# A change to a kernel

A Trainium2 kernel in raw Bass. Each change is traced through the code before it is run; then its result is given, and at the end why.

## The inputs

From the reference program:

~~~python
D_MODEL = 1024
BATCH = 1
SEQ = 1024
DEPTH = 1
DEC_BATCH = 8
DEC_SEQ = 1
PAST_LEN = 8192
PAGE_SIZE = 128
EPS = 1e-6
Q_BLOCK = 128
MLA_HEADS = 8
MLA_NOPE = 64
MLA_ROPE = 32
MLA_V = 64
Q_LORA = 256
KV_LORA = 128
ROPE_BASE = 10000.0
MLA_SCALE = (MLA_NOPE + MLA_ROPE) ** -0.5
DSA_HEADS = 8
DSA_HEAD_DIM = 64
DSA_SCALE = DSA_HEAD_DIM ** -0.5
IDX_HEADS = 8
IDX_DIM = 64
IDX_TOPK_MAX = 256
REL_BUCKETS = 32
REL_MAX_DIST = 128
N_EXPERTS = 64
TOP_K = 6
N_GROUPS = 8
TOPK_GROUPS = 4
D_EXPERT = 256
D_SHARED = 256
ROUTED_SCALE = 2.5
EXPERT_BLOCK = 128
MLA_OUT = MLA_HEADS * MLA_V
DSA_OUT = DSA_HEADS * DSA_HEAD_DIM
MIX_WIDTH = MLA_OUT + DSA_OUT
IN_SIZES = (Q_LORA, KV_LORA, MLA_ROPE, DSA_OUT, DSA_OUT, DSA_OUT, IDX_HEADS * IDX_DIM, IDX_DIM, IDX_HEADS)
D_IN = Q_LORA + KV_LORA + MLA_ROPE + 3 * DSA_OUT + IDX_HEADS * IDX_DIM + IDX_DIM + IDX_HEADS
kernel_name = 'hymba_mla_dsa_moe_adaln_step'
~~~

The reference program's inputs, by name, type and shape:

~~~text
x_prompt: float32 [1, 1024, 1024]
x_sample: float32 [8, 1, 1024]
cache_mla_latent: float32 [1, 640, 128, 128]
cache_mla_krope: float32 [1, 640, 128, 32]
cache_dsa_k: float32 [1, 640, 128, 8, 64]
cache_dsa_v: float32 [1, 640, 128, 8, 64]
cache_idx_k: float32 [1, 640, 128, 64]
page_table: int32 [8, 64]
c_prompt: float32 [1, 1024]
c_sample: float32 [8, 1024]
rel_bias: float32 [32, 8]
w_ada: float32 [1, 1024, 6144]
b_ada: float32 [1, 6144]
g_attn_norm: float32 [1, 1024]
w_in: float32 [1, 1024, 2536]
g_q_lora: float32 [1, 256]
w_q_up: float32 [1, 256, 768]
g_kv_lora: float32 [1, 128]
w_kv_up: float32 [1, 128, 1024]
g_mla_qn: float32 [1, 64]
g_mla_qr: float32 [1, 32]
g_mla_kn: float32 [1, 64]
g_mla_kr: float32 [1, 32]
g_dsa_q: float32 [1, 64]
g_dsa_k: float32 [1, 64]
w_out: float32 [1, 1024, 1024]
g_ffn_norm: float32 [1, 1024]
w_router: float32 [1, 1024, 64]
b_router: float32 [1, 64]
w_e_gu: float32 [1, 64, 1024, 512]
w_e_down: float32 [1, 64, 256, 1024]
w_s_gu: float32 [1, 1024, 512]
w_s_down: float32 [1, 256, 1024]
~~~

## The kernel

This version passes the check below. Parts that the changes do not touch are left out, as marked.

~~~python
import math
from contextlib import ExitStack
import numpy as np
import concourse.bass as bass
from concourse import mybir
F32 = mybir.dt.float32
I32 = mybir.dt.int32
U32 = mybir.dt.uint32
BF16 = mybir.dt.bfloat16
ALU = mybir.AluOpType
ACT = mybir.ActivationFunctionType
AX = mybir.AxisListType
RMAX = bass.bass_isa.ReduceOp.max
P = 128
D = 1024
KD = D // P
# ... lines 17 to 28 left out
NE, TK, NG, TKG, DE = 64, 6, 8, 4, 256
# ... lines 30 to 46 left out
def shape_constants():
    c = {}
    i, j = np.arange(P)[:, None], np.arange(P)[None, :]
    c["ident"] = (i == j)
# ... lines 51 to 115 left out
def build(nc, T):
    root = ExitStack()
    with root:
# ... lines 119 to 124 left out
        def alloc(ctx):
            def sb(name, shape, dt=F32):
                return ctx.enter_context(nc.sbuf_tensor(stage_name[0] + name, shape, dt))
            def ps(name, dt=F32):
                return ctx.enter_context(nc.psum_tensor(stage_name[0] + name, [P, 512], dt))
            return sb, ps
# ... lines 131 to 182 left out
def stage_ada(nc, T, G, sem, sb, ps):
# ... lines 184 to 195 left out
    pt, pg, pm, pb = ps("pt"), ps("pg"), [ps(f"pm{i}") for i in range(NB3)], [ps(f"pb{i}") for i in range(NB3)]
# ... lines 197 to 199 left out
    with nc.Block() as block:
# ... lines 201 to 232 left out
        def _(pe):
            pe.wait_ge(s_k, 16)
            pe.wait_ge(s_sc, 2)
            for k in range(KD):
                m = pe.transpose(pt[:, k * NC9:(k + 1) * NC9], sc[:, k * P:(k + 1) * P], c("ident")[0:NC9, 0:NC9])
            m.then_inc(s_cT, 1)
            pe.transpose(pg[:, 0:2 * KD], gr[:, :], c("ident")[0:2 * KD, 0:2 * KD]).then_inc(s_gt, 1)
# ... lines 240 to 248 left out
            for b in range(NB3):
                pe.wait_ge(s_mod, b + 1)
                for z in range(4):
                    m = pe.transpose(pb[b][:, z * P:(z + 1) * P], mod[:, b, z * P:(z + 1) * P], c("ident"))
# ... lines 253 to 284 left out
def stage_in(nc, T, G, sem, sb, ps):
    c = G["c"]
    NTT = NT + 1
# ... lines 288 to 310 left out
    pt = [ps("pt0"), ps("pt1")]
    pp = [ps("pp0"), ps("pp1")]
    pq, pk, pv = [ps("mq0"), ps("mq1")], ps("mk"), ps("mv")
    pA = pv
# ... lines 315 to 322 left out
    with nc.Block() as block:
# ... lines 324 to 377 left out
        def _(act):
            def norm_x(t):
# ... lines 380 to 389 left out
                act.activation(xn[t % 2][0:R, :], x[0:R, :], ACT.Copy, scale=st[0:R, 2, t:t + 1]).then_inc(s_xn, 1)
# ... lines 391 to 396 left out
            def take(t, g):
# ... lines 398 to 403 left out
                if order[t] < NT:
                    act.activation(pr[t % 3][:, a:b], pp[(5 * t + g) % 2][:, 0:b - a], ACT.Copy).then_inc(s_e, 1)
                elif g < 4:
                    act.activation(pr[t % 3][0:NS, a:b], pp[5 * t % 2][32 * g:32 * g + NS, :], ACT.Copy).then_inc(s_e, 1)
                else:
                    for j in range(4):
                        m = act.activation(pr[t % 3][0:NS, a + j * rest:a + (j + 1) * rest], pp[(5 * t + 1) % 2][32 * j:32 * j + NS, 0:rest], ACT.Copy)
# ... lines 411 to 414 left out
            for step in range(NTT + 2):
# ... lines 416 to 421 left out
                if t >= 0:
                    if t:
                        act.wait_ge(s_rd, t)
                    for b in range(8):
                        act.wait_ge(s_tT, 8 * t + b + 1)
                        if b < 4:
                            act.activation(tq[0:QK, 4 * b:4 * b + 4, :], pt[b % 2][0:QK, :].rearrange("p (a q) -> p a q", a=4),
                                           ACT.Copy).then_inc(s_te, 1)
                        else:
                            m = 4 if b < 7 else 1
                            act.activation(td[:, 4 * (b - 4):4 * (b - 4) + m, :], pt[b % 2][:, 0:m * P].rearrange("p (a q) -> p a q", a=m),
                                           ACT.Copy).then_inc(s_te, 1)
# ... lines 434 to 437 left out
                if 0 <= t < NTT:
# ... lines 439 to 441 left out
                    act.activation(vm[t % 2][0:R_[t], :], pv[0:R_[t], :], ACT.Copy).then_inc(s_vc, 1)
# ... lines 443 to 449 left out
        def _(pe):
            def turn_h(t):
# ... lines 452 to 459 left out
                for k in range(KD):
                    m = pe.transpose(pt[k // 4][:, (k % 4) * P:(k % 4) * P + R], xn[t % 2][0:R, k * P:(k + 1) * P],
                                     c("ident")[0:R, 0:R])
# ... lines 463 to 492 left out
            def turn_operands(t):
# ... lines 494 to 502 left out
                for b, srcs in enumerate(bank):
                    if 8 * t + b >= 2:
                        pe.wait_ge(s_te, 8 * t + b - 1)
                    for a, src in enumerate(srcs):
                        m = pe.transpose(pt[b % 2][0:src.shape[1], a * P:a * P + R], src, c("ident")[0:R, 0:R])
                    m.then_inc(s_tT, 1)
            def low_rank_turn(t):
# ... lines 510 to 512 left out
                I = c("ident")[0:R, 0:R]
# ... lines 514 to 516 left out
                for k in range(2):
                    pe.transpose(pA[:, k * P:k * P + R], ql[0:R, k * P:(k + 1) * P], I)
                pe.transpose(pA[:, 256:256 + R], ckv[t % 2][0:R, :], I).then_inc(s_ckT, 1)
# ... lines 520 to 545 left out
        def _(dve):
# ... lines 547 to 554 left out
            def norm(parts, src, cnt, w, R):
                s3 = sq[0:R, 0:cnt * w].rearrange("p (c w) -> p c w", c=cnt)
                link(dve.tensor_tensor(s3, src, src, ALU.mult))
                dve.tensor_reduce(r16[0:R, 0, 0:cnt], s3, AX.X, ALU.add).then_inc(s_root, 1)
# ... lines 559 to 596 left out
            def mix(t):
# ... lines 598 to 614 left out
                go(dve.tensor_copy(qlT[:, :, 0:R], pA[:, 0:256].rearrange("p (k r) -> p k r", k=2)[:, :, 0:R]))
                link(dve.tensor_copy(ckvT[:, 0:R], pA[:, 256:256 + R]))
# ... lines 617 to 641 left out
def stage_prompt(nc, T, G, sem, sb, ps):
# ... lines 643 to 661 left out
def prompt_scores(nc, T, G, sem, sb, ps, U, W, FIRST, widths, at):
# ... lines 663 to 671 left out
    pS = [[[ps(f"iS{i}{a}{b}") for b in range(2)] for a in range(2)] for i in range(2)]
    s_k, s_wi, s_q, s_s, s_r, s_a, s_v, s_rel, s_bd, s_bv, s_bo, s_bt = (
        sem("ix_" + n) for n in ("k", "wi", "q", "s", "relu", "acc", "v", "rel", "biasd", "biasv", "biaso", "biast"))
    with nc.Block() as block:
# ... lines 676 to 713 left out
        def _(act):
# ... lines 715 to 726 left out
            act.activation(vb[:, :], pS[0][0][0][0:H, 0:384], ACT.Copy).then_inc(s_bv, 1)
# ... lines 728 to 753 left out
def attend(nc, T, G, sem, sb, ps, U, thr, FIRST, widths, at):
# ... lines 755 to 763 left out
    S = [[sb(f"S{i}{a}", [P, SEQ]) for a in range(2)] for i in range(2)]
# ... lines 765 to 786 left out
    pS = [[ps(f"aS{a}{b}") for b in range(2)] for a in range(2)]
    pT = [ps("aT0"), ps("aT1")]
    pO = [ps("aO0"), ps("aO1")]
# ... lines 790 to 810 left out
    with nc.Block() as block:
# ... lines 812 to 871 left out
        def _(pe):
# ... lines 873 to 892 left out
            def turn(n):
                for x in range(gfirst[n], gfirst[n + 1]):
# ... lines 895 to 898 left out
                    for b in range(cnt):
                        m = pe.transpose(pT[x % 2][:, b * P:(b + 1) * P], S[n % 2][a][:, (b0 + b) * P:(b0 + b + 1) * P], c("ident"))
                    m.then_inc(s_T, 1)
            def inverse_sums(n):
# ... lines 903 to 905 left out
                for b in range(2):
                    m = pe.matmul(pO[(n + 1) % 2][64 * b:64 * b + 64, P:2 * P], rs[:, n % 2, b:b + 1].to_broadcast([P, 64]), c("ident"), start=True, stop=True)
                m.then_inc(s_inv, 1)
            def pv(n):
# ... lines 910 to 941 left out
                elif n == TURN:
                    pe.wait_ge(s_zi, 32)
                    for a in range(2):
                        m = pe.transpose(pO[0][:, 384 + 16 * a:400 + 16 * a], zld[a], c("ident")[0:16, 0:16])
# ... lines 946 to 954 left out
        def evac(eng, n, dve):
            for x in range(gfirst[n], gfirst[n + 1]):
                if on_dve[x] == dve:
# ... lines 958 to 964 left out
                    else:
                        eng.activation(dst, pT[x % 2][:, 0:cnt * P], ACT.Copy).then_inc(s_eva, 1)
        @block.scalar
        def _(act):
# ... lines 969 to 983 left out
            def take_inverse(n):
# ... lines 985 to 987 left out
                act.activation(RB[n % 2][:, :], pO[(n + 1) % 2][:, P:2 * P], ACT.Copy).then_inc(s_inve, 1)
# ... lines 989 to 996 left out
        def _(dve):
# ... lines 998 to 1016 left out
            def scale_and_max(n):
# ... lines 1018 to 1024 left out
                for a in range(2):
# ... lines 1026 to 1040 left out
                    dve.tensor_reduce(mx[:, k, a:a + 1], mxp[:, k, a, 0:len(parts)], AX.X, ALU.max, negate=True).then_inc(s_nm, 1)
# ... lines 1042 to 1146 left out
def scoped(nc):
# ... lines 1148 to 1150 left out
    def ps(name, w=512):
        return ctx.enter_context(nc.psum_tensor(name, [P, w], F32))
    return ctx, sb, ps
def stage_index(nc, T, G, sem, sb, ps):
# ... lines 1155 to 1169 left out
    pT, pS, pZ = [ps(f"dT{i}") for i in range(4)], [ps("dS0"), ps("dS1")], [ps("dZ0"), ps("dZ1")]
# ... lines 1171 to 1175 left out
    with nc.Block() as block:
# ... lines 1177 to 1196 left out
        def _(pe):
            pe.wait_ge(s_q, 64)
            for h in range(H):
                m = pe.transpose(pZ[0][:, h * NS:(h + 1) * NS], qr[:, h, :, :].rearrange("b a d -> b (a d)"), c("ident")[0:NS, 0:NS])
# ... lines 1201 to 1204 left out
            def turns(g):
# ... lines 1206 to 1208 left out
                for j in range(4):
# ... lines 1210 to 1212 left out
                    for a in range(4):
                        s = 8 * j + 2 * a
                        m = pe.transpose(pT[j][:, a * P:(a + 1) * P], KI[g % NKI][:, s:s + 2, :].rearrange("p s d -> p (s d)"), c("ident"))
# ... lines 1216 to 1245 left out
        def _(act):
            def evac(u):
# ... lines 1248 to 1250 left out
                act.activation(KT[u % 8][:, :], pT[u % 4][:, :], ACT.Copy).then_inc(s_eva, 1)
# ... lines 1252 to 1262 left out
        def _(dve):
# ... lines 1264 to 1275 left out
            link(dve.tensor_reduce(fs[:, :], fp[:, :, :], AX.X, ALU.add))
            link(dve.tensor_scalar(fs[:, :], fs[:, :], IDX ** -0.5, 0.0, ALU.mult, ALU.max))
            link(dve.tensor_tensor(fs[:, :], fs[:, :], wf[:, :], ALU.mult))
            link(dve.tensor_reduce(fw[:, :], fs[:, :], AX.X, ALU.add))
# ... lines 1280 to 1311 left out
def sample_mla(nc, T, G, sem, sb, ps, pagef, W, thr, FIRST, widths, at):
# ... lines 1313 to 1315 left out
    NR = 11
# ... lines 1317 to 1348 left out
    pT, pN = ps("eT0"), ps("eN")
    pO, pF, pD, pC = pN[:, 256:384], pN[:, 384:400], pN[:, 400:416], pN[:, 416:416 + NP2]
    pK = [ps(f"eK{i}", 1024) for i in range(3)]
# ... lines 1352 to 1410 left out
    with nc.Block() as block:
# ... lines 1412 to 1439 left out
        def _(pool):
# ... lines 1441 to 1466 left out
            ahead = NR - 8
            for pr in range(NP2):
                if pr + 1 < NP2:
                    for j in range(ahead):
# ... lines 1471 to 1474 left out
                if pr + 1 < NP2:
                    for j in range(ahead, 8):
                        chunk(pr + 1, j)
        @block.tensor
        def _(pe):
            I8 = c("ident")[0:NS, 0:NS]
# ... lines 1481 to 1485 left out
            for h in range(H):
                m = pe.transpose(pK[h // 4][0:64, (h % 4) * P:(h % 4 + 1) * P], Wkv[:, h, 0:NOPE], c("ident"))
# ... lines 1488 to 1494 left out
            def turn(u):
# ... lines 1496 to 1506 left out
                for a in range(cnt):
# ... lines 1508 to 1511 left out
                    m = pe.transpose(pT[0:src.shape[1], a * P:(a + 1) * P], src, c("ident"))
# ... lines 1513 to 1573 left out
        def _(act):
# ... lines 1575 to 1585 left out
            def evac(u):
# ... lines 1587 to 1597 left out
                act.activation(LT[u % 3][0:r, 0:cnt * P], pT[0:r, 0:cnt * P], ACT.Copy).then_inc(s_ev, 1)
# ... lines 1599 to 1632 left out
        def _(dve):
# ... lines 1634 to 1750 left out
            def finish(pr, step):
                num = num_[pr % 2]
                if step == 2:
                    link(dve.tensor_scalar(num[:, PAGE, :], num[:, PAGE, :], c("fresh_neg"), None, ALU.add))
                    if pr < NP2 - 1:
                        link(dve.tensor_reduce(m8[:, :], num[:, :, :].rearrange("p s h -> p h s"), AX.X, ALU.max))
                    else:
                        link(dve.tensor_reduce(m8[:, :], num[:, EARLY:NSL, :].rearrange("p s h -> p h s"), AX.X, ALU.max))
# ... lines 1759 to 1771 left out
                elif step == 6:
# ... lines 1773 to 1775 left out
                    for a in range(2):
                        r = slice(64 * a, 64 * a + 64)
                        link(dve.tensor_reduce(sums[r, a, :], P16[r, :, 8 * a:8 * a + 8].rearrange("p s h -> p h s"), AX.X, ALU.add))
# ... lines 1779 to 1787 left out
            for u, (pr, ch, k, cnt) in enumerate(uses):
                cg = 9 * pr + ch
                if k >= 0:
                    n = slots_in(cg)
                    for a in range(cnt):
# ... lines 1793 to 1800 left out
                        dve.tensor_reduce(ssqc[cg % 2][:, n - 1 - tau, :], SQ[kn % 4].rearrange("p (h d) -> p h d", h=H),
                                          AX.X, ALU.add).then_inc(s_red, 1)
# ... lines 1803 to 1806 left out
                        if cg == NCG - 2 and tau == 14:
                            link(dve.tensor_reduce(m8e[:, :], num_[pr % 2][:, 0:EARLY, :].rearrange("p s h -> p h s"), AX.X, ALU.max))
# ... lines 1809 to 1824 left out
def stage_out(nc, T, G, sem, sb, ps):
# ... lines 1826 to 1846 left out
    S, bias, top, X = sb("yS", [P, 16, H]), sb("ybias", [P, 16, H]), sb("ytop", [P, NS, H]), sb("yX", [P, 16, 2 * H])
# ... lines 1848 to 1851 left out
    pO, pF = ps("yO"), ps("yF")
# ... lines 1853 to 1857 left out
    pT, pM, pY, pR = [ps(f"oT{i}") for i in range(2)], ps("oM"), [ps("oY0"), ps("oY1")], ps("oR")
# ... lines 1859 to 1864 left out
    with nc.Block() as block:
# ... lines 1866 to 1935 left out
        def _(pe):
            def turn_sample():
                pe.wait_ge(s_mi, 16)
                pe.wait_ge(s_mid, 1)
                for k in range(KD):
                    m = pe.transpose(pM[:, k * NS:(k + 1) * NS], mi[:, k * P:(k + 1) * P], c("ident")[0:NS, 0:NS])
                m.then_inc(s_mt, 1)
            def out(t, R):
# ... lines 1944 to 1949 left out
                if t == NT:
                    for n in range(2):
                        for k in range(KD):
                            g = k % 4
                            m = pe.matmul(pY[n][32 * g:32 * g + 32, :], mT[t % 2][:, k, 0:32], Wo[:, k, n * 512:(n + 1) * 512],
                                          start=(k < 4), stop=(k >= 4))
                        m.then_inc(s_part, 1)
                    for n in range(2):
                        pe.wait_ge(s_kept, n + 1)
                        pe.matmul(pY[n][0:R, :], c("fold16")[:, 0:NS], junk[:, n * 512:(n + 1) * 512], start=True, stop=True).then_inc(s_y, 1)
                    return
                for n in range(2):
                    if t == 0:
                        pe.wait_ge(s_w[n], 16)
                    for k in range(KD):
                        m = pe.matmul(pY[n][0:R, :], mT[t % 2][:, k, 0:R], Wo[:, k, n * 512:(n + 1) * 512], start=(k == 0), stop=(k == KD - 1))
                    m.then_inc(s_y, 1)
            def route(t, R):
# ... lines 1968 to 1970 left out
                for k in range(KD):
                    m = pe.transpose(pT[k // 4][:, (k % 4) * P:(k % 4) * P + R], h2[t % 2][0:R, k * P:(k + 1) * P], c("ident")[0:R, 0:R])
# ... lines 1973 to 1983 left out
            def values(i):
                if i == 0:
                    pe.wait_ge(s_p, 1)
                    for j in range(16):
                        m = pe.matmul(pM[0:NS, 128:128 + 2 * H], c("col7")[:, 7 - j // 2:15 - j // 2], X[:, j, :], start=(j == 0), stop=(j == 15))
# ... lines 1989 to 2018 left out
        def _(act):
            def mt():
                act.wait_ge(s_mt, 1)
                act.wait_ge(s_y, 2 * (NT - 1))
                act.activation(mT[NT % 2][:, :, 0:NS], pM[:, 0:KD * NS].rearrange("p (k r) -> p k r", k=KD), ACT.Copy).then_inc(s_mte, 1)
            def ht(t, R):
# ... lines 2025 to 2027 left out
                for n in range(2):
# ... lines 2029 to 2031 left out
                    act.activation(hT[:, 4 * n:4 * n + 4, 0:R], pT[n][:, :].rearrange("p (k r) -> p k r", k=4)[:, :, 0:R], ACT.Copy).then_inc(s_hte, 1)
            act.wait_ge(s_z, 1)
            for t, R in tiles():
                if t == NT:
                    mt()
                    act.wait_ge(s_ss, NT)
                    for n in range(2):
                        act.wait_ge(s_part, n + 1)
                        act.activation(junk[:, n * 512:(n + 1) * 512], pY[n][:, :], ACT.Copy).then_inc(s_kept, 1)
# ... lines 2041 to 2050 left out
                if t == 3:
                    act.wait_ge(s_sub, 1)
                    act.activation(X[:, :, 0:H], S[:, :, :], ACT.Exp).then_inc(s_exp, 1)
# ... lines 2054 to 2057 left out
        def _(dve):
# ... lines 2059 to 2074 left out
            def relative_bias(a, b):
                for h in range(a, b):
                    link(dve.tensor_tensor(M2[:, :, :], M[:, :, :], rd[:, :, h].unsqueeze(1).to_broadcast([P, 16, nb]), ALU.mult))
                    link(dve.tensor_reduce(bias[:, :, h], M2[:, :, :], AX.X, ALU.add))
            def fresh_scores():
# ... lines 2080 to 2082 left out
                link(dve.tensor_reduce(sfr[:, :], q8[:, :].rearrange("b (h d) -> b h d", h=H), AX.X, ALU.add))
                dve.tensor_tensor(sfd[:, :, :], sfr[:, :].unsqueeze(1).to_broadcast([NS, NS, H]),
                                  c("ident")[0:NS, 0:NS].unsqueeze(2).to_broadcast([NS, NS, H]), ALU.mult).then_inc(s_sf, 1)
            def scores(a, b):
                for j in range(a, b):
# ... lines 2088 to 2090 left out
                    dve.tensor_reduce(S[:, j, :], KS[j % 4][:, :].rearrange("p (h d) -> p h d", h=H), AX.X, ALU.add).then_inc(s_sj, 1)
            def finish_scores():
# ... lines 2093 to 2096 left out
                link(dve.tensor_tensor(X[:, :, H:2 * H].rearrange("p (b a) h -> p b a h", a=2), f,
                                       isf[:, :].rearrange("p (b a) -> p b a", a=2).unsqueeze(3).to_broadcast([P, NS, 2, H]), ALU.mult))
                link(dve.tensor_tensor(S[:, :, :], S[:, :, :], X[:, :, H:2 * H], ALU.add))
# ... lines 2100 to 2107 left out
            def split():
                dve.wait_ge(s_exp, 1)
                link(dve.tensor_tensor(PN[:, :, 0:H], X[:, :, 0:H], wide(notf), ALU.mult))
                dve.tensor_tensor(X[:, :, H:2 * H], X[:, :, 0:H], wide(isf), ALU.mult).then_inc(s_p, 1)
# ... lines 2112 to 2130 left out
            for t, R in tiles():
# ... lines 2132 to 2138 left out
                for n in range(2):
# ... lines 2140 to 2151 left out
                    link(dve.tensor_tensor(x1[0:R, t, sl], pY[n][0:R, :], mod["ga"][a][0:R, sl], ALU.mult))
# ... lines 2153 to 2180 left out
def stage_dispatch(nc, T, G, sem, sb, ps):
    c, lg = G["c"], G["lg"]
    NTT = NT + 1
# ... lines 2184 to 2188 left out
    SC, BI, S1, tot, car, pre = (borrow(2, NTT * NE * x, NTT * NE, NTT) for x in range(6))
# ... lines 2190 to 2202 left out
    pA, pC, pZ = (ps(f"g{n}") for n in "ACZ")
    pB, pD, pE, pL = pZ[:, 0:64], pZ[:, 64:128], pA[:, 0:P], pZ[:, 256:256 + NBLK]
    WG, WD = sb("hWG", [P, KD, 2 * DE]), sb("hWD", [P, 2, D])
    X, Y = [sb(f"hX{i}", [P, D]) for i in range(2)], [sb(f"hY{i}", [P, D]) for i in range(2)]
    XT, AT = [sb(f"hXT{i}", [P, KD, P]) for i in range(2)], [sb(f"hAT{i}", [P, 2, P]) for i in range(2)]
    sg, gu, av = ([sb(f"h{n}{i}", [P, w]) for i in range(2)] for n, w in (("sg", DE), ("gu", 2 * DE), ("av", DE)))
    pX, pG, pH, pY = ps("hT"), ps("hG"), ps("hA"), [ps("hO0"), ps("hO1")]
# ... lines 2210 to 2217 left out
    with nc.Block() as block:
        @block.sync
        def _(sp):
            sp.dma_start(br[:, :], T["b_router"].to_broadcast([P, NE])).then_inc(s_in, 16)
            def load(m):
                if m >= 2:
                    sp.wait_ge(s_hxt, 2 * (m - 1))
                sp.dma_start(X[m % 2][:, :], T["h2"][m * P:(m + 1) * P, :]).then_inc(s_hx[m % 2], 16)
# ... lines 2226 to 2243 left out
        def _(act):
            act.activation(SC[:, :, :], lg[:, :, :], ACT.Sigmoid).then_inc(s_sg, 1)
            def take_x(m):
                if m < NTT:
                    for n in range(2):
# ... lines 2249 to 2251 left out
                        act.activation(XT[m % 2][:, 4 * n:4 * n + 4, :], pX[:, :].rearrange("p (k r) -> p k r", k=4), ACT.Copy).then_inc(s_hxe, 1)
            def take_gu(m):
# ... lines 2254 to 2256 left out
                act.activation(sg[m % 2][:, :], pG[:, 0:DE], ACT.Sigmoid).then_inc(s_hsg, 1)
                act.activation(gu[m % 2][:, :], pG[:, :], ACT.Copy).then_inc(s_hsg, 1)
            def take_a(m):
                act.wait_ge(s_hat, m + 1)
                if m >= 2:
                    act.wait_ge(s_hy, 2 * (m - 1))
                act.activation(AT[m % 2][:, :, :], pH[:, 0:2 * P].rearrange("p (k r) -> p k r", k=2), ACT.Copy).then_inc(s_hate, 1)
            def take_y(m):
                if m >= 2:
                    act.wait_ge(s_hz, 2 * (m - 1))
                for n in range(2):
                    act.wait_ge(s_hy, 2 * m + n + 1)
                    act.activation(Y[m % 2][:, n * 512:(n + 1) * 512], pY[n][:, :], ACT.Copy).then_inc(s_hye, 1)
            take_x(0)
            for m in range(NTT + 1):
                take_x(m + 1)
                if m:
                    take_a(m - 1)
# ... lines 2275 to 2279 left out
        def _(pool):
# ... lines 2281 to 2287 left out
            for m in range(NTT):
# ... lines 2289 to 2293 left out
                pool.tensor_tensor(av[m % 2][:, :], sg[m % 2][:, :], gu[m % 2][:, DE:2 * DE], ALU.mult).then_inc(s_ha, 1)
# ... lines 2295 to 2297 left out
        def _(pe):
            def turn_x(m, n):
# ... lines 2300 to 2305 left out
                for k in range(4):
                    mm = pe.transpose(pX[:, k * P:(k + 1) * P], X[m % 2][:, (4 * n + k) * P:(4 * n + k + 1) * P], c("ident"))
                mm.then_inc(s_hxt, 1)
            def gate_up(m, n):
# ... lines 2310 to 2317 left out
                for k in range(4 * n, 4 * n + 4):
                    mm = pe.matmul(pG[:, :], XT[m % 2][:, k, :], WG[:, k, :], start=(k == 0), stop=(k == KD - 1))
                if n:
                    mm.then_inc(s_hgu, 1)
            def turn_a(m):
                pe.wait_ge(s_ha, m + 1)
                if m:
                    pe.wait_ge(s_hate, m)
                for k in range(2):
                    mm = pe.transpose(pH[:, k * P:(k + 1) * P], av[m % 2][:, k * P:(k + 1) * P], c("ident"))
                mm.then_inc(s_hat, 1)
            def down(m):
# ... lines 2330 to 2332 left out
                for n in range(2):
                    if m:
                        pe.wait_ge(s_hye, 2 * (m - 1) + n + 1)
                    for k in range(2):
                        mm = pe.matmul(pY[n][:, :], AT[m % 2][:, k, :], WD[:, k, n * 512:(n + 1) * 512], start=(k == 0), stop=(k == 1))
                    mm.then_inc(s_hy, 1)
            def counts():
                pe.wait_ge(s_sel, 1)
                for w, (p0, p1) in (("ones", (pA[:, :], pB)), ("before", (pC[:, :], pD))):
# ... lines 2342 to 2344 left out
            def lists():
                pe.wait_ge(s_eb, 1)
                pe.transpose(pE[0:5, :], eb[:, :], c("ident")).then_inc(s_et, 1)
# ... lines 2348 to 2354 left out
            for m in range(NTT + 1):
# ... lines 2356 to 2358 left out
                if m:
                    turn_a(m - 1)
# ... lines 2361 to 2368 left out
        def _(dve):
# ... lines 2370 to 2377 left out
            link(dve.tensor_reduce(m1[:, :, :], g4(BI), AX.X, ALU.max))
            link(dve.tensor_tensor(g4(S1), g4(BI), bc(m1), ALU.is_equal))
            link(dve.tensor_reduce(cn[:, :, :], g4(S1), AX.X, ALU.add))
            link(dve.scalar_tensor_tensor(out=S1[:, :, :], in0=S1[:, :, :], scalar=NEG, in1=BI[:, :, :], op0=ALU.mult, op1=ALU.add))
            link(dve.tensor_reduce(m2[:, :, :], g4(S1), AX.X, ALU.max))
# ... lines 2383 to 2393 left out
            link(dve.tensor_reduce(gr[:, :, :], pw[:, :, :, :], AX.X, ALU.add))
# ... lines 2395 to 2402 left out
            link(dve.tensor_reduce(need[:, :], S1[:, :, :], AX.X, ALU.add))
# ... lines 2404 to 2408 left out
            link(dve.tensor_tensor(S1[:, :, :], S1[:, :, :], S2[:, :, :], ALU.add))
            link(dve.tensor_tensor(SEL[:, :, :], S1[:, :, :], c("is_token").unsqueeze(2).to_broadcast(sh), ALU.mult))
            dve.sem_inc(s_sel, 1)
            link(dve.tensor_tensor(GT[:, :, :], SC[:, :, :], S1[:, :, :], ALU.mult))
            link(dve.tensor_reduce(sums[:, :], GT[:, :, :], AX.X, ALU.add))
            link(dve.reciprocal(sums[:, :], sums[:, :]))
            link(dve.tensor_tensor(GT[:, :, :], GT[:, :, :], sums[:, :].unsqueeze(2).to_broadcast(sh), ALU.mult))
            link(dve.tensor_scalar(GT[:, :, :], GT[:, :, :], ROUTED_SCALE, None, ALU.mult))
            dve.wait_ge(s_cnt, 1)
            link(dve.tensor_copy(f(tot)[:, 0:512], pA[:, :]))
            link(dve.tensor_copy(f(tot)[:, 512:W], pB))
            link(dve.tensor_copy(f(pre)[:, 0:512], pC[:, :]))
            link(dve.tensor_copy(f(pre)[:, 512:W], pD))
            link(dve.memset(car[:, 0, :], 0.0))
            for t in range(1, NTT):
                link(dve.tensor_tensor(car[:, t, :], car[:, t - 1, :], tot[:, t - 1, :], ALU.add))
            link(dve.tensor_tensor(nb[:, :], car[:, NTT - 1, :], tot[:, NTT - 1, :], ALU.add))
            link(dve.tensor_scalar(nbi[:, :], nb[:, :], float(GRP - 1), None, ALU.add))
            link(dve.tensor_scalar(nbi[:, :], nbi[:, :], 6, None, ALU.arith_shift_right))
            link(dve.tensor_copy(nb[:, :], nbi[:, :]))
            link(dve.tensor_tensor_scan(be[:, :], ones[:, :], nb[:, :], 0.0, ALU.mult, ALU.add))
            link(dve.tensor_scalar(nqi[:, :], be[:, NE - 1:NE], 3.0, None, ALU.add))
            link(dve.tensor_scalar(nqi[:, :], nqi[:, :], 2, None, ALU.arith_shift_right))
            link(dve.tensor_copy(nq[:, :], nqi[:, :]))
            for v in range(4):
                link(dve.tensor_scalar(reach[:, v:v + 1], nq[:, :], float(v), c("part"), ALU.mult, ALU.add))
                link(dve.tensor_scalar(S1[:, 0, :], be[:, :], reach[:, v:v + 1], 0.0, ALU.is_le, ALU.add, accum_out=eb[:, v:v + 1]))
                link(dve.tensor_scalar(S1[:, 0, :], be[:, :], reach[:, v:v + 1], 0.0, ALU.is_equal, ALU.add, accum_out=first[:, v:v + 1]))
            link(dve.tensor_scalar(eb[:, 0:4], eb[:, 0:4], float(NE - 1), None, ALU.min))
            link(dve.tensor_scalar(first[:, :], first[:, :], 1.0, c("row0"), ALU.min, ALU.subtract))
            link(dve.tensor_scalar(first[:, :], first[:, :], 0.0, None, ALU.max))
            link(dve.scalar_tensor_tensor(out=eb[:, 0:4], in0=first[:, :], scalar=float(NE), in1=eb[:, 0:4], op0=ALU.mult, op1=ALU.add))
            link(dve.tensor_copy(eb[:, 4:5], nq[:, :]))
            dve.sem_inc(s_eb, 1)
            link(dve.tensor_tensor(nb[:, :], be[:, :], nb[:, :], ALU.subtract))
            link(dve.tensor_scalar(nb[:, :], nb[:, :], float(GRP), 1.0, ALU.mult, ALU.add))
            link(dve.tensor_tensor(SV[:, :, :], pre[:, :, :], car[:, :, :], ALU.add))
            link(dve.tensor_tensor(SV[:, :, :], SV[:, :, :], nb[:, :].unsqueeze(1).to_broadcast(sh), ALU.add))
            link(dve.tensor_tensor(SV[:, :, :], SV[:, :, :], SEL[:, :, :], ALU.mult))
            for t in range(NTT):
                link(dve.max(slotf[:, t, :], SV[:, t, :]))
            for v in range(3):
                link(dve.tensor_scalar(cut[:, v:v + 1], nq[:, :], float(GRP * (v + 1)), None, ALU.mult))
            link(dve.tensor_scalar(back[:, :], nq[:, :], -4.0 * GRP, float(GRP), ALU.mult, ALU.add))
            link(dve.tensor_scalar(slot[:, :, :], slotf[:, :, :], -1.0, None, ALU.add))
            link(dve.tensor_scalar(part[:, :, :], slot[:, :, :], GRP - 1, None, ALU.bitwise_and))
            link(dve.tensor_tensor(slot[:, :, :], slot[:, :, :], part[:, :, :], ALU.subtract))
            link(dve.tensor_scalar(place[:, :, :], slot[:, :, :], 4.0, None, ALU.mult))
            link(dve.tensor_tensor(place[:, :, :], place[:, :, :], part[:, :, :], ALU.add))
            link(dve.tensor_scalar(posf[:, :, :], slotf[:, :, :], -1.0, None, ALU.add))
            for v in range(3):
                link(dve.tensor_scalar(lane[:, :, :], posf[:, :, :], cut[:, v:v + 1], back[:, 0:1], ALU.is_ge, ALU.mult))
                link(dve.tensor_tensor(place[:, :, :], place[:, :, :], lane[:, :, :], ALU.add))
            link(dve.tensor_copy(slot[:, :, :], place[:, :, :]))
            link(dve.tensor_scalar(part[:, :, :], slot[:, :, :], P - 1, None, ALU.bitwise_and))
            link(dve.tensor_copy(posf[:, :, :], part[:, :, :]))
            link(dve.tensor_scalar(part[:, :, :], slot[:, :, :], 7, None, ALU.arith_shift_right))
            link(dve.tensor_copy(blkf[:, :, :], part[:, :, :]))
            for t in range(NTT):
                dve.tensor_tensor(A[t][:, :, :], c("iota").unsqueeze(1).to_broadcast([P, TK, P]),
                                  posf[:, t, 0:TK].unsqueeze(2).to_broadcast([P, TK, P]), ALU.is_equal)
                for k in range(TK):
                    m = dve.tensor_scalar(B[t][:, k, :], c("iota")[:, 0:NBLK], blkf[:, t, k:k + 1], tokf[:, t:t + 1], ALU.is_equal, ALU.mult)
                m.then_inc(s_AB, 1)
            dve.wait_ge(s_et, 1)
            dve.tensor_copy(G["expert"][:, :], pE[0:5, :]).then_inc(s_ex, 1)
            for k in range(TK):
                link(dve.tensor_tensor(S2[:, :, :], SV[:, :, :], slotf[:, :, k:k + 1].to_broadcast(sh), ALU.is_equal))
                link(dve.tensor_tensor(S2[:, :, :], S2[:, :, :], GT[:, :, :], ALU.mult))
                link(dve.tensor_reduce(G["gate"][:, :, k], S2[:, :, :], AX.X, ALU.add))
            link(dve.tensor_scalar(place[:, :, :], place[:, :, :], 0.0, None, ALU.max))
            link(dve.tensor_copy(G["slot"][:, :, :], place[:, :, :]))
            dve.wait_ge(s_lt, 1)
            link(dve.memset(G["list"][:, NBLK:NBLK + 2], 0))
            link(dve.tensor_copy(G["list"][:, 0:NBLK], pL))
            for m in (NT - 1, NT):
                R = P if m < NT else NS
                dve.wait_ge(s_hye, 2 * (m + 1))
                link(dve.tensor_tensor(Y[m % 2][0:R, :], Y[m % 2][0:R, :], gf[:, :] if m < NT else gfs[:, :], ALU.mult))
                link(dve.tensor_tensor(z[0:R, m, :], z[0:R, m, :], Y[m % 2][0:R, :], ALU.add))
# ... lines 2489 to 2494 stand in the diff
    XT = [sb(f"{pre}XT{i}", [P, KD, P]) for i in range(2)]
    sg = [sb(f"{pre}sg{i}", [P, DE]) for i in range(2)]
    av = [sb(f"{pre}av{i}", [P, DE]) for i in range(2)]
# ... lines 2498 to 2504 stand in the diff
    s_st = [sem(f"{pre}st{i}") for i in range(2)]
    s_z, s_wd0 = sem(pre + "z"), [sem(f"{pre}wd_first{i}") for i in range(4)]
    s_gh, s_wb = sem(pre + "gu_half"), [sem(f"{pre}w_low{i}") for i in range(4)]
    half = lambda m: slice(4 * m, 4 * m + 4)
    out = T["yblk"]
    def run(eng, pair):
        used = eng.value_load(G["nblk"][0:1, 0:1], min_val=0, max_val=NQ)
        with eng.Fori(0, NQ // 2) as i:
            for q in range(2):
                with eng.If(i * 2 + q < used):
                    pair(i, q)
    with nc.Block() as block:
        @block.sync
        def _(sp):
            def weights(i, j):
                load = [sp.value_load(G["loads"][0:1, bass.ds(i * 2 + (v * NQ + j), 1)], min_val=0, max_val=2 * NE - 1) for v in range(4)]
                for u in range(2):
                    for m, (used, landed) in enumerate(((s_gh, s_w), (s_gu, s_wb))):
                        sp.wait_ge(used, i * 4 + (2 * j + u + 3))
                        for v in (2 * u, 2 * u + 1):
                            if m == 0:
                                sp.wait_ge(G["s_wg"][v], 16)
                            rows = T["w_e_gu"][0, bass.ds(load[v] % NE, 1), 512 * m:512 * m + 512, :]
                            sp.dma_start(WG[v][:, half(m), :], rows.rearrange("a (k p) n -> p (a k) n", p=P),
                                         cond=load[v] >= NE, bounds_check="skip_entire_dma").then_inc(landed[v], 16)
                for v in range(4):
                    sp.wait_ge(s_y, i * 8 + (4 * j + 2 * (v // 2) + 5))
                    sp.wait_ge(s_wd0[v], 16)
                    sp.dma_start(WD[v][:, :, :], T["w_e_down"][0, bass.ds(load[v] % NE, 1)].rearrange("a (k p) n -> p (a k) n", p=P),
                                 cond=load[v] >= NE, bounds_check="skip_entire_dma").then_inc(s_wd[v], 16)
            expert = [sp.value_load(G["loads"][0:1, v * NQ:v * NQ + 1], min_val=0, max_val=NE - 1) for v in range(4)]
            for v in range(4):
                sp.dma_start(WD[v][:, :, :], T["w_e_down"][0, bass.ds(expert[v], 1)].rearrange("a (k p) n -> p (a k) n", p=P)).then_inc(s_wd0[v], 16)
            run(sp, weights)
        @block.gpsimd
        def _(pool):
            def fetch(b):
                pool.indirect_dma_start(out=X[b][:, :], out_offset=None, in_=T["h2"],
                                        in_offset=bass.IndirectOffsetOnAxis(ap=ix[b][:, 0:1], axis=0)).then_inc(s_x[b], 16)
            def gather_next(i, q):
                for u in range(2):
                    b, ahead = 2 * (1 - q) + u, 2 * q + 2 + u
                    pool.wait_ge(s_xt, i * 8 + (2 * ahead + 1))
                    pool.tensor_copy(ix[b][:, :], G["list"][:, bass.ds(i * 4 + ahead, 1)]).then_inc(s_ix, 1)
                    pool.wait_ge(s_ix, i * 4 + (ahead + 1))
                    pool.sem_inc(s_k, 1)
                    fetch(b)
            for u in range(2):
                pool.tensor_copy(ix[u][:, :], G["list"][:, u:u + 1]).then_inc(s_ix, 1)
                pool.wait_ge(s_ix, u + 1)
                pool.sem_inc(s_k, 1)
                fetch(u)
            run(pool, gather_next)
        @block.tensor
        def _(pe):
            for s, start in ((s_xt, XT0), (s_gu, GU0), (s_gh, GU0), (s_at, 1), (s_y, Y0)):
                pe.sem_inc(s, start)
# ... lines 2562 to 2570 stand in the diff
                def turn_next(u):
# ... lines 2572 to 2580 stand in the diff
                        pe.wait_ge((s_wb if n else s_w)[2 * u + v], i * 32 + (q * 16 + 16))
                    if n == 0:
                        pe.wait_ge(s_a, n0 + 1)
                    pe.wait_ge(s_xe, (n0 + u) * 2 + n + 1 + 2)
                    for k in range(4 * n, 4 * n + 4):
                        for v in range(2):
                            r = slice(GRP * v, GRP * v + GRP)
                            m = pe.matmul(pG[u][r, :], XT[u][:, k, r], WG[2 * u + v][:, k, :], start=(k == 0), stop=(k == KD - 1))
                    m.then_inc(s_gu if n else s_gh, 1)
                def turn_a(u):
# ... lines 2591 to 2597 stand in the diff
                        pe.wait_ge(s_ate, n0 + u + 1 + 1)
                        for v in range(2):
                            pe.wait_ge(s_wd[2 * u + v], i * 32 + (q * 16 + 16))
                    pe.wait_ge(s_ye, (n0 + u) * 2 + n + 1)
                    for k in range(2):
                        for v in range(2):
                            r = slice(GRP * v, GRP * v + GRP)
                            m = pe.matmul(pY[n][r, :], AT[u][:, k, r], WD[2 * u + v][:, k, n * 512:(n + 1) * 512], start=(k == 0), stop=(k == 1))
                    m.then_inc(s_y, 1)
# ... lines 2607 to 2615 stand in the diff
                turn_first(u)
            run(pe, pair)
        @block.scalar
        def _(act):
            act.sem_inc(s_ye, 2)
            act.sem_inc(s_ate, 1)
            for u in range(2):
                act.dma_start(T["pad"][u:u + 1, :], c("iota")[0:1, :]).then_inc(s_st[u], 16)
            def pair(i, q):
                n0 = i * 4 + 2 * q
                def sigmoid(u):
                    act.wait_ge(s_gu, n0 + u + 1 + GU0)
                    act.wait_ge(s_a1, n0 + 1)
                    act.activation(sg[u][:, :], pG[u][:, 0:DE], ACT.Sigmoid).then_inc(s_sg, 1)
# ... lines 2630 to 2636 stand in the diff
                        act.wait_ge(s_st[u], (i * 2 + q) * 16 + 16)
# ... lines 2638 to 2645 stand in the diff
                    act.wait_ge(s_ye, (n0 + u) * 2 + 2 + 2)
                    act.dma_start(out.rearrange("(t p) d -> t p d", p=P)[bass.ds(n0 + u, 1)].rearrange("a p d -> p (a d)"),
                                  Y[u][:, :]).then_inc(s_st[u], 16)
            run(act, pair)
        @block.vector
        def _(dve):
            dve.sem_inc(s_xe, 2)
# ... lines 2653 to 2659 stand in the diff
                    take_x(u, n)
            def pair(i, q):
                n0 = i * 4 + 2 * q
                for u in range(2):
                    dve.wait_ge(s_sg, n0 + u + 1)
                    dve.tensor_tensor(sg[u][:, :], sg[u][:, :], pG[u][:, 0:DE], ALU.mult).then_inc(s_a1, 1)
                    dve.wait_ge(s_a1, n0 + u + 1 + 1)
                    dve.wait_ge(s_at, n0 + 1)
                    dve.tensor_tensor(av[u][:, :], sg[u][:, :], pG[u][:, DE:2 * DE], ALU.mult).then_inc(s_a, 1)
                for u in range(2):
                    for n in range(2):
                        dve.wait_ge(s_xt, i * 8 + (4 * q + 4 + 2 * u + n + 1 + XT0))
                        dve.wait_ge(s_gu, n0 + u + 1 + GU0)
                        take_x(u, n)
            run(dve, pair)
    with nc.Block() as block:
        @block.sync
        def _(sp):
            pairs = sp.value_load(G["nblk"][0:1, 0:1], min_val=1, max_val=NQ)
            for u in range(2):
                sp.wait_ge(s_st[u], pairs * 16 + 16)
            sp.sem_inc(s_z, 1)
def stage_combine(nc, T, G, sem, sb, ps):
    c = G["c"]
    NE_ = 3
    NV = 2
    z = G["z"]
    acc = [sb(f"cacc{i}", [P, D]) for i in range(2)]
    E = [sb(f"cE{i}", [P, TK, D]) for i in range(NE_)]
    W = [sb(f"cW{i}", [P, TK - NV, P]) for i in range(2)]
    gf, gfs = sb("cgf", [P, D]), sb("cgfs", [NS, D])
    pS = [[ps(f"cS{i}{n}") for n in range(2)] for i in range(2)]
    s_m, s_v, s_w, s_p, s_t, s_a, s_z, s_o = (sem("cb_" + n) for n in ("m", "v", "w", "p", "t", "a", "z", "o"))
    s_ev, s_ep = [sem(f"cb_ev{i}") for i in range(NE_)], [sem(f"cb_ep{i}") for i in range(NE_)]
    y_p, y_s = T["o0"][0], T["o1"].rearrange("b s d -> (b s) d")
    with nc.Block() as block:
        @block.sync
        def _(sp):
            sp.dma_start(gf[:, :], T["mod"][NS:NC9, 5 * D:6 * D].to_broadcast([P, D])).then_inc(s_m, 16)
            sp.dma_start(gfs[:, :], T["mod"][0:NS, 5 * D:6 * D]).then_inc(s_m, 16)
            for t, R in tiles():
                sp.wait_ge(s_z, t + 1)
                sp.dma_start(token_rows(y_p, y_s, t), z[0:R, t, :]).then_inc(s_o, 16)
            sp.wait_ge(s_o, 16 * (NT + 1))
        @block.gpsimd
        def _(pool):
            for t, R in tiles():
                if t >= NE_:
                    pool.wait_ge(s_p, t - NE_ + 1)
                    pool.wait_ge(s_a, t - NE_ + 1)
                for k in list(range(NV, TK)) + list(range(NV)):
                    pool.indirect_dma_start(out=E[t % NE_][0:R, k, :], out_offset=None, in_=T["yblk"],
                                            in_offset=bass.IndirectOffsetOnAxis(ap=G["slot"][0:R, t, k:k + 1], axis=0)
                                            ).then_inc((s_ev if k < NV else s_ep)[t % NE_], 16)
        @block.scalar
        def _(act):
            for t, R in tiles():
                if t >= 2:
                    act.wait_ge(s_p, t - 1)
                for k in range(NV, TK):
                    a = act.activation(W[t % 2][0:R, k - NV, 0:R], c("ident")[0:R, 0:R], ACT.Copy, scale=G["gate"][0:R, t, k:k + 1])
                a.then_inc(s_w, 1)
        @block.tensor
        def _(pe):
            for t, R in tiles():
                pe.wait_ge(s_w, t + 1)
                pe.wait_ge(s_ep[t % NE_], 16 * (TK - NV) * (t // NE_ + 1))
                if t >= 2:
                    pe.wait_ge(s_t, t - 1)
                for n in range(2):
                    for k in range(NV, TK):
                        m = pe.matmul(pS[t % 2][n][0:R, :], W[t % 2][0:R, k - NV, 0:R], E[t % NE_][0:R, k, n * 512:(n + 1) * 512],
                                      start=(k == NV), stop=(k == TK - 1))
                m.then_inc(s_p, 1)
        @block.vector
        def _(dve):
            link = serial(dve, s_v)
            dve.wait_ge(s_m, 32)
            for t, R in tiles():
                a = acc[t % 2][0:R, :]
# ... lines 2740 to 2783 left out
~~~

## The check

Each version is built for the chip and then run in the instruction-level simulator with its race detector on. The run must end, and the outputs must be finite and agree with the reference within bounds. A version can fail by a data race, a semaphore race, a deadlock, NaN or inf, wrong values, a read of memory that it has not written, or a refusal by the build. The simulator fills memory that was never written with NaN and refuses most reads of bytes that still belong to an earlier tile. The race detector takes semaphore waits and drains, with what follows from them, as order. Queue order serves between TensorE's matmuls and transposes, except in the row-tile case below; on another engine it does not order a compute instruction's write after an earlier compute instruction's read, whatever the distance. It also counts as data races, when nothing orders them, two engines on one PSUM bank and 32-partition quadrant, reads included; two matmuls from different row tiles of one tiling mode into one bank and quadrant; and two Pool instructions in which different Q7 cores both read or both write the same 16 partitions, the cores being counted from each operand's start partition. A wait on an engine's compute instruction covers its earlier compute instructions. Most reads of SBUF or PSUM bytes last written under another tensor's name are refused, padding included.

## Change 1, to the kernel above

~~~diff
--- before.py
+++ after.py
@@ -2489,6 +2489,7 @@
 def stage_routed(nc, T, G, sem, sb, ps):
     c, pre = G["c"], "ex_"
     GU0, Y0, XT0 = 4, 7, 7
+    NBX = 3
     WG = G["ex_WG"]
     WD = [sb(f"{pre}WD{i}", [P, 2, D]) for i in range(4)]
     X = [sb(f"{pre}X{i}", [P, D]) for i in range(4)]
@@ -2498,7 +2499,7 @@
     AT = [sb(f"{pre}AT{i}", [P, 2, P]) for i in range(2)]
     Y = [sb(f"{pre}Y{i}", [P, D]) for i in range(2)]
     ix = [sb(f"{pre}ix{i}", [P, 1], I32) for i in range(4)]
-    pX, pG, pA, pY = [ps(pre + "pX0"), ps(pre + "pX1")], [ps(pre + "pG0"), ps(pre + "pG1")], ps(pre + "pA"), [ps(pre + "pY0"), ps(pre + "pY1")]
+    pX, pG, pA, pY = [ps(f"{pre}pX{i}") for i in range(NBX)], [ps(pre + "pG0"), ps(pre + "pG1")], ps(pre + "pA"), [ps(pre + "pY0"), ps(pre + "pY1")]
     names = ("ix", "xt", "xe", "gu", "sg", "a1", "a", "at", "ate", "y", "ye", "k")
     s_ix, s_xt, s_xe, s_gu, s_sg, s_a1, s_a, s_at, s_ate, s_y, s_ye, s_k = (sem(pre + n) for n in names)
     s_w, s_wd, s_x = ([sem(f"{pre}{n}{i}") for i in range(4)] for n in ("w", "wd", "x"))
@@ -2562,9 +2563,11 @@
             def turn_first(u):
                 pe.wait_ge(s_x[u], 16)
                 for n in range(2):
-                    pe.wait_ge(s_xe, 2 * u + n + 1)
+                    g = 2 * u + n
+                    if g >= NBX:
+                        pe.wait_ge(s_xe, 2 + g - NBX + 1)
                     for k in range(4):
-                        m = pe.transpose(pX[n][:, k * P:(k + 1) * P], X[u][:, (4 * n + k) * P:(4 * n + k + 1) * P], c("ident"))
+                        m = pe.transpose(pX[g % NBX][:, k * P:(k + 1) * P], X[u][:, (4 * n + k) * P:(4 * n + k + 1) * P], c("ident"))
                     m.then_inc(s_xt, 1)
             def pair(i, q):
                 n0 = i * 4 + 2 * q
@@ -2572,9 +2575,13 @@
                     b, ahead = 2 * (1 - q) + u, 2 * q + 2 + u
                     pe.wait_ge(s_x[b], i * 16 + (16 * q + 16))
                     for n in range(2):
-                        pe.wait_ge(s_xe, i * 8 + (2 * ahead + n + 1))
+                        g = 2 * u + n
+                        if g < NBX:
+                            pe.wait_ge(s_xe, i * 8 + (4 * q + 2 + 4))
+                        else:
+                            pe.wait_ge(s_xe, i * 8 + (4 * q + 2 + 4 + g - NBX + 1))
                         for k in range(4):
-                            m = pe.transpose(pX[n][:, k * P:(k + 1) * P], X[b][:, (4 * n + k) * P:(4 * n + k + 1) * P], c("ident"))
+                            m = pe.transpose(pX[g % NBX][:, k * P:(k + 1) * P], X[b][:, (4 * n + k) * P:(4 * n + k + 1) * P], c("ident"))
                         m.then_inc(s_xt, 1)
                 def gate_up(u, n):
                     for v in range(2):
@@ -2591,7 +2598,7 @@
                     pe.wait_ge(s_a, n0 + u + 1 + 1)
                     pe.wait_ge(s_ate, n0 + u + 1)
                     for k in range(2):
-                        m = pe.transpose(pA[:, k * P:(k + 1) * P], av[u][:, k * P:(k + 1) * P], c("ident"))
+                        m = pe.transpose(pA[:, (2 * u + k) * P:(2 * u + k + 1) * P], av[u][:, k * P:(k + 1) * P], c("ident"))
                     m.then_inc(s_at, 1)
                 def down(u, n):
                     if n == 0:
@@ -2607,9 +2614,11 @@
                 for u in range(2):
                     for n in range(2):
                         gate_up(u, n)
+                turn_a(0)
+                turn_next(0)
+                turn_a(1)
+                turn_next(1)
                 for u in range(2):
-                    turn_a(u)
-                    turn_next(u)
                     for n in range(2):
                         down(u, n)
             for u in range(2):
@@ -2630,7 +2639,7 @@
                 def take_a(u):
                     act.wait_ge(s_at, n0 + u + 1 + 1)
                     act.wait_ge(s_y, n0 * 2 + Y0)
-                    act.activation(AT[u][:, :, :], pA[:, 0:2 * P].rearrange("p (k r) -> p k r", k=2), ACT.Copy).then_inc(s_ate, 1)
+                    act.activation(AT[u][:, :, :], pA[:, 2 * u * P:2 * (u + 1) * P].rearrange("p (k r) -> p k r", k=2), ACT.Copy).then_inc(s_ate, 1)
                 def take_y(u, n):
                     act.wait_ge(s_y, (n0 + u) * 2 + n + 1 + Y0)
                     if n == 0:
@@ -2638,8 +2647,9 @@
                     act.activation(Y[u][:, n * 512:(n + 1) * 512], pY[n][:, :], ACT.Copy).then_inc(s_ye, 1)
                 sigmoid(0)
                 sigmoid(1)
+                take_a(0)
+                take_a(1)
                 for u in range(2):
-                    take_a(u)
                     for n in range(2):
                         take_y(u, n)
                 for u in range(2):
@@ -2653,7 +2663,7 @@
             dve.sem_inc(s_a1, 1)
             dve.sem_inc(s_a, 1)
             def take_x(u, n):
-                dve.tensor_copy(XT[u][:, 4 * n:4 * n + 4, :], pX[n][:, :].rearrange("p (k r) -> p k r", k=4)).then_inc(s_xe, 1)
+                dve.tensor_copy(XT[u][:, 4 * n:4 * n + 4, :], pX[(2 * u + n) % NBX][:, :].rearrange("p (k r) -> p k r", k=4)).then_inc(s_xe, 1)
             for u in range(2):
                 for n in range(2):
                     dve.wait_ge(s_xt, 2 * u + n + 1 + XT0)
~~~

### Trace

1. The hunks in order:
 - A constant `NBX = 3` is added.
 - `pX` grows from two PSUM tensors to three.
 - `turn_first` picks bank `g % NBX` with `g = 2u+n`, and waits on `s_xe` only for `g = 3`.
 - `turn_next` picks the bank the same way, with two new `s_xe` thresholds.
 - `turn_a` writes columns `2u*128 ..` of `pA` instead of always 0..255.
 - The order in PE's `pair` becomes turn_a(0), turn_next(0), turn_a(1), turn_next(1), then four downs.
 - `take_a` reads the matching half of `pA`.
 - The scalar engine runs take_a(0), take_a(1), then the four take_y.
 - `take_x` reads bank `(2u+n) % NBX`.

2. PSUM space. `ps` allocates [P, 512] float32, which is 2 KiB, one bank. The count is pX 3 + pG 2 + pA 1 + pY 2 = 8. The Trainium skill gives 8 banks per partition. Is one held elsewhere? `stage_dispatch` takes gA, gC, gZ, hT, hG, hA, hO0 and hO1, eight on its own through the same kind of `ps`, and `prompt_scores` takes 2x2x2 = 8. No bank is therefore held outside the stages, and eight fit.

3. `turn_first` banks are g = 0,1,2,3 -> 0,1,2,0. DVE opens with `dve.sem_inc(s_xe, 2)`, and each take adds 1. The only reuse is g = 3 on bank 0, and its wait is 2+3-3+1 = 3, which means one take is complete, namely g = 0 from bank 0. The takes run in the order g = 0..3 on one engine, each behind `s_xt >= 2u+n+1+7`. The value 8 needs PE's start of 7 plus the first transpose group. Removing the waits at g = 0,1 loses nothing, since the old thresholds 1 and 2 were met by the initial 2 alone. At g = 2 the old wait protected bank 0; the target is now bank 2, unused in this stage until then.

4. `turn_next` thresholds, with p = 2i+q so `i*8+4q` = 4p. Before the takes of pair p, the count is 2 + 4 + 4p. For g < 3 the wait is 4p+6, so every earlier take is complete: bank 0's last reader (g = 3 of the previous round), bank 1's (g = 1) and bank 2's (g = 2). For g = 3 the wait is 4p+6+0+1 = 4p+7, the first take of this round, which is bank 0's reader. Trip p = 0 gives 6,6,6,7. Trip p = 1 (i=0, q=1) gives 10,10,10,11. Trip p = 2 (i=1, q=0) gives 14,14,14,15. In each trip, while PE writes banks 1 and 2, DVE reads a different bank or one already complete.

5. Does DVE read the right bank? `take_x` uses `(2*u+n) % NBX`, the same index as PE in both the opening loop and `pair`. The wait there is 4p+4+2u+n+1+7: start 7, four opening groups, then this round's g+1. The s_xt order is still (0,0),(0,1),(1,0),(1,1) because turn_next(0) precedes turn_next(1). All 512 columns are written by four 128-wide transposes before the read.

6. Is XT overwritten too early? take_x in pair p waits for `s_gu >= n0+u+1+GU0`, which is gate_up(u,1) of this pair. PE completes matmuls in program order, so gate_up(u,0) is covered too. The following gate_up waits `s_xe >= (n0+u)*2+n+1+2`; for p = 1, u = 0, n = 0 that is 7, the fifth take, which belongs to block 2. This matches.

7. `pA`, one shared bank. turn_a(0) waits `s_ate >= n0+1`: start 1 and two per pair, so all earlier take_a are complete. turn_a(1) waits `s_ate >= n0+2`, so take_a(0) of this pair has finished reading before PE writes the bank again. take_a(0) waits `s_at >= n0+2`, which is start 1 plus 2p plus the first turn_a; take_a(1) waits n0+3. Hence PE and the scalar engine never touch the bank together, even though the columns differ. Columns 256..511 end at 512, inside the bank. The float32 transposes of u = 1 clear written bits but not data, and the data of u = 0 has been copied by then anyway.

8. `AT`: both take_a now come before any take_y of the pair. take_a waits `s_y >= n0*2+7`: start 7 and four downs per pair, so all downs of earlier pairs are done and both AT tiles are free. down(u,0) waits `s_ate >= n0+u+2`, which is take_a(u). With u = 1, take_a(1) may run while down(0) reads AT[0]; these are different tiles.

9. Is there a cycle through the new order? PE at turn_a(1) needs take_a(0) and av(1). take_a(0) follows sigmoid(1) on the scalar engine, which needs only gate_up(1,1) and earlier a1 counts. av(1) needs `s_at >= n0+1`, earlier pairs only. PE at turn_next(1), g = 3, needs take_x(0,0), which DVE reaches after av(1) and which needs g = 0 from turn_next(0), already issued. take_a(1) needs turn_a(1), ahead of the downs; take_y needs the downs, which need `s_ate` and `s_ye` only from earlier instructions and the weight loads. No circle appears.

10. Gather into X. Pool waits `s_xt >= i*8+2*ahead+1`. For p = 1, ahead = 4, block 4 goes into X[0], threshold 9 = 7+2, so block 0 has been turned. turn_next in pair p waits for `s_x[b]` at i*16+16q+16: p = 0 uses X[2], X[3] at 16; p = 1 uses X[0], X[1] at 32, their second gather. None of this depends on turn_a or down of the same pair, so moving turn_next(1) ahead of the downs does not stall it for ever.

11. pY, Y and weights. down's `s_ye >= (n0+u)*2+n+1`, with start 2, means all takes before the previous one are complete, which covers the same pY bank two uses back. The s_y order (u,n) is unchanged, so take_y's and the WD reloads' counts hold: for p = 1, u = 0 WD is rewritten at s_y >= 9 = 7+2, after down(0) of pair 0. pG is freed by `s_a >= n0+1` as printed, untouched.

12. Last pair and skipped pairs. The last live pair still turns and takes two blocks ahead, and the following `If` bodies are skipped on all engines by the same `used`, so no wait is left behind. `s_xe` has only DVE as incrementer and `s_at`, `s_xt`, `s_y` only PE, so no new wait can be met by a mixed set of increments.

13. Weighing. No open fault remains. The riskiest new access is the g = 3 transpose into bank 0 within the same round, closed by `pe.wait_ge(s_xe, i * 8 + (4 * q + 2 + 4 + g - NBX + 1))`; next comes turn_a(1) into the bank that take_a(0) reads, closed by `pe.wait_ge(s_ate, n0 + u + 1)`. The version is expected to pass.

Verdict before the run: it passes the check (chance of passing: 93 in 100).

### Result

The version passed the check. It also gave the right result on a Trainium2 chip.

## Why change 1 passed

A near version failed with a data race:

~~~text
PsumBankConflict: PSUM bank conflict (core 0): PE WRITE(routed_ex_pA) and the earlier Activation READ(routed_ex_pA) both use PSUM bank 5, partitions 0-31, and nothing orders them: the earlier instruction is Activation instruction #1761 and engine PE is only synchronized with Activation instructions through #1760.
Prior Instruction I-22816 : ACT Activation wait:S[ex_y]>=R[Activation_tmp_22813] out=[dt.float32@routed_ex_AT0_set:[[256, 128], [1, 256]]] in=[dt.float32@routed_ex_pA_set:[[512, 128], [1, 256]], 0, 1, 0] func=ActivationFunctionType.Copy  update:S[ex_ate]++1
[cut]
~~~

From that version to this one:

~~~diff
--- before.py
+++ after.py
@@ -2597,5 +2597,5 @@
                 def turn_a(u):
                     pe.wait_ge(s_a, n0 + u + 1 + 1)
-                    pe.wait_ge(s_ate, n0 + 1)
+                    pe.wait_ge(s_ate, n0 + u + 1)
                     for k in range(2):
                         m = pe.transpose(pA[:, (2 * u + k) * P:(2 * u + k + 1) * P], av[u][:, k * P:(k + 1) * P], c("ident"))
~~~

The easiest place to break was the shared tensor `pA`. Block 1 now uses other columns than block 0, but all 512 float32 columns are one bank. The rule, from the Trainium skill's PSUM page and the checker's stated bank rule, is that two engines may not access one bank and quadrant unordered, even at disjoint columns.

Before the change, `down(0, 0)` stood between the two turns and waited for `s_ate` at `n0 + u + 1 + 1`, so `take_a(0)` was already complete. The new order puts both turns ahead of the downs, and `pe.wait_ge(s_ate, n0 + u + 1)` now carries that order alone. `s_ate` starts at 1 and gains two per pair, so u = 1 waits for n0+2, the first take of this pair.

The near version waits for `n0 + 1` at both u, which earlier pairs already satisfy. Its message names an Activation read of `routed_ex_pA` into `routed_ex_AT0`, instruction #1761, while PE is synchronized only through #1760. That read is `take_a(0)`; the PE write is likely `turn_a(1)`. Bank 5 fits three `pX` and two `pG` banks before `pA`. A chip run of the near version: not run.

The trace in hindsight. The forecast was right. Step 7 decided it: it counted `s_ate` as "start 1 and two per pair", found that turn_a(1) waits for n0+2, and noted that PE and the scalar engine must not meet in the bank "even though the columns differ". The near version's message confirms that reading. The result also settles the open counts of steps 4 and 10, the three-bank rotation and the gather thresholds, and step 9's absence of a cycle. Step 7 did not mention that the old order was protected by the wait in `down(0, 0)`.

To carry over. When PE work is reordered so that two writes into one PSUM bank come closer together, recount the semaphore wait of the second write against the other engine's read of the first. Giving the writes separate columns of the bank does not replace that wait.
